# A change to a kernel

A Trainium2 kernel in raw Bass. Each change is traced through the code before it is run; then its result is given, and at the end why.

## The inputs

From the reference program:

~~~python
D_MODEL = 1024
BATCH = 1
SEQ = 256
DEPTH = 2
N_A_LAYERS = DEPTH // 2
N_B_LAYERS = DEPTH - N_A_LAYERS
D_RNN = D_MODEL
LRU_BLOCKS = 4
LRU_BLOCK_W = D_RNN // LRU_BLOCKS
CONV_W = 4
LRU_C = 8.0
N_HEADS = 8
HEAD_DIM = D_MODEL // N_HEADS
ROT_DIM = HEAD_DIM // 4
ROPE_THETA = 500000.0
MOBA_BLOCK = 256
MOBA_TOPK = 3
Q_CHUNK = 64
N_EXPERTS = 64
N_GROUPS = 8
TOPK_GROUPS = 4
TOPK_EXPERTS = 8
D_EXPERT = 256
D_SHARED = 256
ROUTED_SCALE = 2.5
MOE_ROW_BLOCK = 256
PLE_DIM = 256
DN_ALPHA = (2 * DEPTH) ** 0.25
DN_BETA = (8 * DEPTH) ** -0.25
LN_EPS = 1e-5
kernel_name = 'yoco_rglru_moba_moe_deepnorm'
~~~

The reference program's inputs, by name, type and shape:

~~~text
x: float32 [1, 256, 1024]
p: float32 [2, 1, 256, 256]
ln_g: float32 [2, 2, 1024]
ln_b: float32 [2, 2, 1024]
a_w_in: float32 [1, 1024, 2048]
a_b_in: float32 [1, 2048]
a_conv_w: float32 [1, 4, 1024]
a_conv_b: float32 [1, 1024]
a_gate_a_w: float32 [1, 4, 256, 256]
a_gate_a_b: float32 [1, 4, 256]
a_gate_i_w: float32 [1, 4, 256, 256]
a_gate_i_b: float32 [1, 4, 256]
a_lambda: float32 [1, 1024]
a_w_out: float32 [1, 1024, 1024]
kv_ln_g: float32 [1024]
kv_ln_b: float32 [1024]
w_kv: float32 [1024, 2048]
b_w_q: float32 [1, 1024, 1024]
b_w_o: float32 [1, 1024, 1024]
router_w: float32 [2, 1024, 64]
router_b: float32 [2, 64]
exp_w_gate: float32 [2, 64, 1024, 256]
exp_w_up: float32 [2, 64, 1024, 256]
exp_w_down: float32 [2, 64, 256, 1024]
sh_w_gate: float32 [2, 1024, 256]
sh_w_up: float32 [2, 1024, 256]
sh_w_down: float32 [2, 256, 1024]
ple_w: float32 [2, 256, 1024]
ple_gate_w: float32 [2, 1024, 1024]
~~~

## The kernel

This version passes the check below. Parts that the changes do not touch are left out, as marked.

~~~python
from contextlib import ExitStack
import numpy as np
import concourse.bass as bass
from concourse import mybir
F32 = mybir.dt.float32
F32R = mybir.dt.float32r
BF16 = mybir.dt.bfloat16
I32 = mybir.dt.int32
ALU = mybir.AluOpType
ACT = mybir.ActivationFunctionType
AX_X = mybir.AxisListType.X
P = 128
D = 1024
KC = D // P
T = 256
TC = T // P
HALF = 512
# ... lines 18 to 20 left out
NE, NG, EPG = 64, 8, 8
TOPG, TOPE = 4, 8
DE = 256
FC = DE // P
ROUTED_SCALE = 2.5
# ... lines 26 to 32 left out
CAP = 64
NJ = T // CAP
OVER = 32
NCOL = NJ * NE + 1
NOBLK = NJ * NE
# ... lines 38 to 40 left out
SHARED_AT = (10, 14)
SIZES = [0 if g in SHARED_AT else 4 if g in (4, 6, 8, 13, 19, 25) else 2 for g in range(26)]
GROUPS = len(SIZES)
HALVED = (3, 25)
STARTS = [sum(SIZES[:g]) for g in range(GROUPS + 1)]
TAIL = STARTS[GROUPS]
IN_GROUP = [g for g in range(GROUPS) for _ in range(SIZES[g])]
ITERS = GROUPS // 2
assert TAIL == NE - 4 and GROUPS % 2 == 0
def ring():
    slots, freed, freed_by = [1, 2, 3, 0, 5, 6], [], []
    for g in range(GROUPS):
        for p in range(STARTS[g], STARTS[g + 1]):
            if p >= RESIDENT:
                slots.append(freed[p - RESIDENT])
            freed.append(slots[p])
            freed_by.append(g)
        if g == SHARED_AT[1]:
# ... lines 59 to 64 stand in the diff
        if q >= TAIL or IN_GROUP[q] in HALVED:
            counts[q // 2 % 4] += 64 if q == RESIDENT else 32
            table[q // 2] = counts[q // 2 % 4]
    return table
GATE_UP = ("gu", "gu_rest")
SHARED_SLOT = 4
SLOT_OF, FREED_BY = ring()
SEVEN = ("mix0", "pg0", "keys0", "query0", "mix1", "pg1")
SUM_ORDER = {"mix": ("t1", "t2", "s1", "s2", "s4", "s3", "t3", "e", "t4"),
             "pg": ("t1", "t2", "s1", "s2", "s4", "s3", "t3", "t4"),
             "keys": ("t1", "t2", "s1", "s2", "s4", "s3", "t3", "t4"),
             "query": ("t1", "s1", "s2", "s4", "s3", "t2", "t3", "t4")}
FIRST_OUT = {"mix0": 1, "pg0": 2, "keys0": 5, "query0": 6, "mix1": 9, "pg1": 10}
assert FREED_BY[RESIDENT:RESIDENT + 2] == [0, 0]
REST = rest_counts()
assert sorted(SLOT_OF[TAIL:TAIL + 2]) == [0, 4] and sorted(SLOT_OF[TAIL + 2:]) == [5, 6]
TABLE = 4 + OVER + 8
NITER_MIN = 1
# ... lines 83 to 89 left out
GU = KC * 2 * DE
# ... lines 91 to 102 left out
def build(nc, xt_d, x_d, pt_d, cst_d, cstb_d, chan_d, rows_d, tab_d, win_d, gates_d, wout_d, shared_d,
          router_d, experts_d, ple_d, pgate_d, wkv_d, wq_d, wo_d, out_d):
    ctx = ExitStack()
    with ctx:
# ... lines 107 to 111 left out
        z = sb("z", [P, TC, D])
        lnp = sb("lnp", [P, 2, D])
        R = sb("scratch", [P, 3, KC, T])
        z_at, lnp_at, scratch_at = (base + i * TC * D * 4 for i in range(3))
        def split(name, shape, offset):
            return nc.alloc_sbuf_tensor_at(name, shape, F32R, offset=offset)
        x_res = sb("x_res", [P, TC, D])
        R2 = sb("scratch2", [P, R2_SIZE])
        xres_at, scratch2_at = base + 3 * TC * D * 4 + KC * T * 4 * 2, base + 4 * TC * D * 4 + KC * T * 4 * 2
# ... lines 121 to 150 left out
        x_hi = split("x_hi", [P, TC, D], z_at)
        x_lo = split("x_lo", [P, TC, D], lnp_at)
# ... lines 153 to 157 left out
        hT = cut(DE).rearrange("p (f s) -> p f s", f=FC)
        ohT = cut_split("onehot_T", [P, T])
        y_hi = split("y_hi", [P, D], xres_at)
        y_lo = split("y_lo", [P, D], xres_at + D * 4)
        wslot = sb("slot_weight", [P, 1])
        routw = flat[:, 4 * D:5 * D].rearrange("p (k e) -> p k e", k=KC)
        rt = flat[:, 5 * D:6 * D].rearrange("p (a c e) -> p a c e", a=8, c=TC)
        shT = flat[:, 4 * D + 2 * P:4 * D + 2 * P + TC * DE].rearrange("p (f c s) -> p f c s", f=FC, c=TC)
# ... lines 166 to 183 left out
        mwT = flat[:, 4 * D:4 * D + 2 * P]
# ... lines 185 to 193 left out
        SUM = [R2[:, i * HALF:i * HALF + HALF].rearrange("p (k s) -> p k s", k=4) for i in range(2)]
        SUM += [flat[:, 5 * D + i * HALF:5 * D + i * HALF + HALF].rearrange("p (k s) -> p k s", k=4) for i in range(2)]
        GSUM = SUM[:2] + [flat[:, 2 * D + i * HALF:2 * D + i * HALF + HALF].rearrange("p (k s) -> p k s", k=4)
                          for i in range(2)]
        joint = R2[:, 2 * HALF:3 * HALF]
        PS = ctx.enter_context(nc.psum_tensor("ps", [P, 8, HALF], F32))
# ... lines 200 to 209 left out
        def S(name):
            if name not in names:
                names[name] = sem(name)
            return names[name]
# ... lines 214 to 218 left out
        def E(s):
            if s == 5:
                return flat
            u = 15 if s == 6 else 3 * s
            return W[:, u:u + 3, :].rearrange("p a n -> p (a n)")
# ... lines 224 to 261 left out
        OUT_PIECES = ((0, 0, HALF), (0, HALF, HALF), (1, HALF, HALF), (1, 0, T), (1, T, T))
# ... lines 263 to 274 left out
        GATE_BANK = {"A": 0, "B": 2, "C": 1, "D": 3}
# ... lines 276 to 279 left out
        KQ_BANK = {"keys0": {"A": 0, "C": 1, "B": 2, "D": 3, "last": 2}, "query0": {"A": 4, "C": 5, "B": 6, "D": 7, "last": 6}}
# ... lines 281 to 283 left out
        KQ_JOINT = {"keys0": joint, "query0": flat[:, 3 * D:3 * D + HALF]}
# ... lines 285 to 297 left out
        def half(h):
            return slice(h * HALF, h * HALF + HALF)
        def own(c):
            return slice(c * P, c * P + P)
        def link(eng, s, counter, ins):
            counter[0] += 1
            ins.then_inc(s, 1)
# ... lines 305 to 307 left out
        def _(sp):
            def load(name, src):
                sp.dma_start(unit(name), src).then_inc(unit_sem[loaded_at[name][0]], 16)
            def gate_up(L, p, src):
                sp.dma_start(E(SLOT_OF[p])[:, 0:GU], src[:, 0:GU]).then_inc(S(f"gu{p // 2 % 4}_loaded_{L}"), 16)
            def gate_up_part(L, p, src, part, k0, k1):
                ks = slice(k0 * 2 * DE, k1 * 2 * DE)
                sp.dma_start(E(SLOT_OF[p])[:, ks], src[:, ks]).then_inc(S(f"{GATE_UP[part]}{p // 2 % 4}_loaded_{L}"), 16)
            def down(L, p, src):
                sp.dma_start(E(SLOT_OF[p])[:, GU:EXPERT], src[:, GU:EXPERT]).then_inc(S(f"down{p // 2 % 4}_loaded_{L}"), 16)
# ... lines 318 to 349 left out
            def expert_loop(L):
                for q in range(RESIDENT, TAIL, 2):
                    ps = range(q, q + 2)
                    if q == FIXED:
                        sp.wait_ge(S("ordered"), L + 1)
                    if q < FIXED:
                        weights = [experts_d[L, p] for p in ps]
                    else:
                        weights = [chosen(L, sp.value_load(order[0:1, L, p:p + 1], min_val=0, max_val=NE - 1)) for p in ps]
                    if q == RESIDENT:
                        sp.wait_ge(S("gu_quarter"), L + 1)
                        for p, w in zip(ps, weights):
                            gate_up_part(L, p, w, 0, 0, KC // 4)
                        sp.wait_ge(S(f"gu_front_{L}"), 1)
                        for p, w in zip(ps, weights):
                            gate_up_part(L, p, w, 1, KC // 4, KC // 2)
                        sp.wait_ge(S(f"gu_mm_{L}"), 1)
                        for p, w in zip(ps, weights):
                            gate_up_part(L, p, w, 1, KC // 2, KC)
                    elif IN_GROUP[q] in HALVED:
                        for p, w in zip(ps, weights):
                            sp.wait_ge(S(f"gu_front_{L}"), FREED_BY[p] + 1)
                            gate_up_part(L, p, w, 0, 0, KC // 2)
                        for p, w in zip(ps, weights):
                            sp.wait_ge(S(f"gu_mm_{L}"), FREED_BY[p] + 1)
                            gate_up_part(L, p, w, 1, KC // 2, KC)
                    else:
                        for p, w in zip(ps, weights):
# ... lines 378 to 382 left out
                    for p, w in zip(ps, weights):
# ... lines 384 to 387 left out
                with sp.Fori(0, n) as i:
                    for b in range(2):
                        ps = [sp.value_load(tab[0:1, L, 1, bass.ds(i * 4 + 2 * b + s, 1)], min_val=0, max_val=NE - 1)
                              for s in range(2)]
                        es = [sp.value_load(order[0:1, L, bass.ds(q, 1)], min_val=0, max_val=NE - 1) for q in ps]
                        freed = sp.value_load(tab[0:1, L, 2, bass.ds(i * 2 + b, 1)], min_val=1, max_val=4 * NE)
                        sp.wait_ge(S(f"gu_front_{L}"), freed)
                        for s in range(2):
                            gate_up_part(L, TAIL + 2 * b + s, chosen(L, es[s]), 0, 0, KC // 2)
                        sp.wait_ge(S(f"gu_mm_{L}"), freed)
                        for s in range(2):
                            gate_up_part(L, TAIL + 2 * b + s, chosen(L, es[s]), 1, KC // 2, KC)
                        freed = sp.value_load(tab[0:1, L, 3, bass.ds(i * 2 + b, 1)], min_val=1, max_val=4 * NE)
                        sp.wait_ge(S(f"down_mm_{L}"), freed)
                        for s in range(2):
                            down(L, TAIL + 2 * b + s, chosen(L, es[s]))
                sp.wait_ge(S(f"down_mm_{L}"), 2 * IN_GROUP[TAIL - 1] + 2)
                load(f"ple_{L}", ple_d[L])
                load(f"ln2_{L}", rows_d[(4 * L + 2) * D:(4 * L + 4) * D].rearrange("(a l) -> a l", a=1).broadcast_to([P, 2 * D]))
# ... lines 407 to 419 left out
            sp.wait_ge(S("down_mm_0"), last * 4 + (2 * GROUPS + 2))
# ... lines 421 to 426 left out
            sp.wait_ge(S("down_mm_0"), n * 4 + 2 * GROUPS)
# ... lines 428 to 460 left out
        def _(pe):
            def mm(out, lhsT, rhs, first, last, shared_bank=False):
                return nc.tensor.matmul(out, lhsT, rhs, start=first, stop=last, skip_group_check=shared_bank)
            def bank(b, n=HALF):
                return PS[:, b, 0:n]
            pe.wait_ge(S("pads0"), 1)
            for _ in range(5):
                mm(bank(0, T), z[:, 0, 0:P], z[:, 0, 0:T], True, True)
            for b in range(KC):
# ... lines 470 to 476 left out
                for k in range(KC):
# ... lines 478 to 481 left out
                    m = mm(bank(4 + b % 4, T), w[:, b % 2, k, :], xT[:, k, :], k == 0, k == KC - 1)
                m.then_inc(S("xb_mm"), 1)
            def gates(b):
# ... lines 485 to 491 left out
                for g in range(2):
                    w = unit(f"gates{g}").rearrange("p (n c d) -> p n c d", n=4, c=2)
                    for cc in range(2):
                        m = mm(PS[:, b % 4, g * T:g * T + T], w[:, n, cc, dc * P:dc * P + P],
                               xc[:, 2 * n + cc, :], cc == 0, cc == 1)
                m.then_inc(S("gate_mm"), 1)
            def y_block(b):
# ... lines 499 to 505 left out
                for k in range(KC):
                    m = mm(bank(4 + b % 4, T), w[:, b % 2, k, :], xT[:, k, :], k == 0, k == KC - 1)
# ... lines 508 to 513 left out
            def product(L, b, lhs, weight):
                for k in range(4):
                    m = mm(bank(b), lhs[:, k, :], weight[:, k, :], k == 0, k == 3)
                m.then_inc(S("mix_mm"), 1)
            def mix(L):
                A, C, B, E = (mix_bank(L, c, h) for c in range(TC) for h in range(2))
# ... lines 520 to 530 left out
                for k in range(4):
                    m = mm(bank(A), mix_lhs(L, 0, 1)[:, k, :], mix_weight(L, 1, 0)[:, k, :], False, k == 3, True)
                m.then_inc(S("mix_mm"), 1)
                pe.wait_ge(S("sums"), sums_at[f"mix{L}", "e"])
                for k in range(4):
                    m = mm(bank(C), SUM[3][:, k, :], mix_weight(L, 1, 1)[:, k, :], False, k == 3, True)
                m.then_inc(S("mix_mm"), 1)
                pe.wait_ge(S("sums"), sums_at[f"mix{L}", "t3"])
                product(L, E, SUM[2], mix_weight(L, 0, 1))
            def last_mix(L, i):
                if i == 0:
                    pe.wait_ge(S("sums"), sums_at[f"mix{L}", "t4"])
                for k in range(4):
                    m = mm(bank(6 + i, T), mix_lhs(L, 1, 1)[:, k, :], mix_weight(L, 0, 0)[:, k, i * T:i * T + T],
# ... lines 545 to 554 left out
            def ple(L, c, h):
                for k in range(2):
                    m = mm(bank(4 + 2 * c + h), ptk[:, k, own(c)], kmajor(f"ple_{L}")[:, k, half(h)], k == 0, k == 1)
                return m
            def moe(L):
                def router(c):
                    for k in range(KC):
                        if k % 4 == 0:
                            pe.wait_ge(S("xT_out"), 12 * L + 2 * c + k // 4 + 1)
                        m = mm(PS[:, 4 + 2 * c, 0:NE], xT[:, k, own(c)], routw[:, k, L * NE:L * NE + NE], k == 0, k == KC - 1)
                    m.then_inc(S("logit_mm"), 1)
                def residual(c, h):
                    mm(bank(2 * c + h), cst[:, C_AI:C_AI + P], x_res[:, c, half(h)], True, False, True)
                def sort():
                    pe.wait_ge(S("placed"), L + 1)
                    pe.wait_ge(S("rank_t_out"), L + 1)
                    for j in range(2):
                        mm(PS[:, 7, j * P:j * P + P], mwT[:, j * P:j * P + P], place, True, True)
                    mm(PS[:, 7, 2 * P:2 * P + NE], crep, place[:, 0:NE], True, True)
                    mm(PS[0:1, 7, 2 * P + NE:3 * P], cst[:, C_CM + 3:C_CM + 4], place[:, 0:NE], True, True
                       ).then_inc(S("sorted_mm"), 1)
                def gather(q, bank_no):
                    for kk in range(2):
                        k = 2 * q + kk
                        for j, part in enumerate((x_hi, x_lo)):
                            for c in range(TC):
                                m = mm(PS[:, bank_no, kk * 2 * P:(kk + 1) * 2 * P], part[:, c, k * P:k * P + P],
                                       oh[:, c, :], j == 0 and c == 0, j == 1 and c == TC - 1)
                    m.then_inc(S(f"gather_mm_{L}"), 1)
                def first_gather():
                    banks = (6, 5, 7)
                    def part(q, x, c, first):
                        for kk in range(2):
                            k = 2 * q + kk
                            m = mm(PS[:, banks[q], kk * 2 * P:(kk + 1) * 2 * P], x[:, c, k * P:k * P + P], oh[:, c, :],
                                   first and kk == 0, x is x_lo and c == TC - 1 and kk == 1, True)
# ... lines 591 to 606 left out
                def scatter(c):
                    for part in (y_hi, y_lo):
                        for h in range(2):
                            mm(bank(2 * c + h), ohT[:, own(c)], part[:, half(h)], False, False, True)
                def last_scatter(c, h):
                    mm(bank(2 * c + h), ohT[:, own(c)], y_hi[:, half(h)], False, False, True)
                    mm(bank(2 * c + h), ohT[:, own(c)], y_lo[:, half(h)], False, True, True).then_inc(S(f"summed_{L}"), 1)
# ... lines 614 to 625 left out
                for _ in range(3):
                    mm(bank(7), cst[:, C_AI:C_AI + P], x_res[:, 1, half(1)], True, True)
                pe.wait_ge(S("picked"), TC * (L + 1))
                for c in range(TC):
                    for cc in range(c + 1):
                        mm(PS[:, 5, c * NE:c * NE + NE], upper_b if cc == c else ones_b, selb[:, cc, 0, :],
                           cc == 0, cc == c).then_inc(S("rank_mm"), 1)
                for cc in range(TC):
                    mm(PS[:, 4, TC * NE:TC * NE + NE], ones_b, selb[:, cc, 0, :], cc == 0, cc == TC - 1)
                for cc in range(TC):
                    m = mm(PS[:, 4, 2 * P:3 * P], selb[:, cc, :, :].rearrange("p a e -> p (a e)"), ones_b,
                           cc == 0, cc == TC - 1)
                m.then_inc(S("rank_mm"), 1)
                residual(1, 1)
                first_gather()
                def overflow():
                    pe.wait_ge(S("over"), 1 * L + 1)
# ... lines 643 to 655 stand in the diff
                            gather(q, 6 + q % 2)
                    if shared:
                        arrived(pe, f"sh0_{L}")
                        arrived(pe, f"sh1_{L}")
                    at_once = 2 if by_pairs else len(slots)
                    for s0 in range(0, len(slots), at_once):
                        pairs = slice(s0 // 2, (s0 + at_once) // 2)
                        for j, n in loads[pairs]:
                            pe.wait_ge(S(f"gu{j}_loaded_{L}"), n)
                        for k in range(KC):
                            if first and k == KC // 2:
                                pe.wait_ge(S(f"gathered_{L}"), 4)
                                pe.wait_ge(S("counted"), L + 1)
                                nc.tensor.transpose(PS[:, 4, 0:P], mrep.rearrange("p c e -> p (c e)"), ident)
                                nc.tensor.transpose(PS[:, 4, P:2 * P], w8.rearrange("p c e -> p (c e)"), ident
                                                    ).then_inc(S("rank_t_mm"), 1)
                            if k == rest_at:
                                for j, n in rests[pairs]:
                                    pe.wait_ge(S(f"gu_rest{j}_loaded_{L}"), n)
                            if b == 0 and k % 2 == 0:
                                pe.wait_ge(S(f"gathered_{L}"), it * 4 + max(k // 2 + 1, 3 if own_gather else 1))
                            for s in range(s0, s0 + at_once):
                                r = b * P + s * rows
                                m = mm(PS[s * rows:s * rows + rows, 6, :], xg[:, k, r:r + rows],
                                       E(slots[s])[:, k * 2 * DE:(k + 1) * 2 * DE], k == 0, k == KC - 1, True)
                            if first and k == KC // 4 - 1:
                                m.then_inc(S("gu_quarter"), 1)
                            if k == KC // 2 - 1 and s0 + at_once == len(slots):
                                m.then_inc(S(f"gu_front_{L}"), 1)
                    m.then_inc(S(f"gu_mm_{L}"), 1)
# ... lines 686 to 698 stand in the diff
                            pe.wait_ge(S(f"gathered_{L}"), it * 4 + (3 + q))
                            gather(q, 2 + q)
                    pe.wait_ge(S(f"hidden_{L}"), g + 1)
# ... lines 702 to 715 stand in the diff
                    if shared:
                        arrived(pe, f"sh2_{L}")
                    pe.wait_ge(S(f"hidT_{L}"), g + 1)
                    if next_gather:
                        pe.wait_ge(S(f"gathered_{L}"), it * 4 + 8)
                    for h in range(2):
# ... lines 722 to 738 stand in the diff
                        overflow()
                pe.wait_ge(S("table"), L + 1)
                n = pe.value_load(tab[0:1, L, 0, TABLE - 1:TABLE], min_val=NITER_MIN, max_val=NITER_MAX)
# ... lines 742 to 757 stand in the diff
                stage = f"pg{L}"
                bank_of = GATE_BANK
                def product(b, lhs, weight, first=True):
                    for k in range(4):
                        m = mm(bank(bank_of[b]), lhs[:, k, :], weight[:, k, :], first and k == 0, k == 3, not first)
                    m.then_inc(S("pgate_mm"), 1)
                def last_product(i):
                    if i == 0:
                        pe.wait_ge(S("sums"), sums_at[stage, "t4"])
                        pe.wait_ge(S("gate_sum"), 4 * L + 1)
                    else:
                        pe.wait_ge(S("pgate"), 5 * L + 1)
                        if L == 0:
                            pe.wait_ge(S("gate_sum"), 4 * L + 2)
                    for k in range(4):
                        m = mm(bank(GATE_LAST[L][i], T), gate_lhs(1, 1)[:, k, :], gate_weight(L, 0, 0)[:, k, i * T:i * T + T],
                               k == 0, k == 3)
# ... lines 775 to 797 left out
                product("D", GSUM[2], gate_weight(L, 0, 1))
# ... lines 799 to 808 left out
            def project(lhs, name, c, h, b, done, ks=range(KC)):
                for k in ks:
                    m = mm(bank(b), lhs[:, k, own(c)], kmajor(f"{name}{k // 2}")[:, k % 2, half(h)], k == 0, k == KC - 1)
# ... lines 812 to 816 left out
            def kq_product(stage, b, lhs, weight, first=True):
                for k in range(4):
                    m = mm(bank(KQ_BANK[stage][b]), lhs[:, k, :], weight[:, k // 2, k % 2, :], first and k == 0, k == 3, not first)
                m.then_inc(S(KQ_MM[stage]), 1)
            def key_halves(j, front):
                cols = slice(0, T) if front else slice(T, 2 * T)
                lhs, weight = kq_lhs("keys0", 0, j), kq_weight("keys0", j, 0)
                for k in range(4):
                    m = mm(PS[:, 0 if front else 1, 0:T], lhs[:, k, :], weight[:, k // 2, k % 2, cols],
# ... lines 826 to 830 left out
            def middle_products(stage):
# ... lines 832 to 846 left out
                kq_product(stage, "D", GSUM[2], kq_weight(stage, 0, 1))
# ... lines 848 to 879 left out
            def head_scores(h):
# ... lines 881 to 883 left out
                mm(PS[:, b, 0:P], qT[:, h, 0:P], kT[:, h, 0:P], True, False, True)
                mm(PS[:, b, 0:P], ident_b, causal_b, False, True, True)
                mm(PS[:, b, P:3 * P], qT[:, h, P:T], kT[:, h, :], True, False, True)
                mm(PS[:, b, 2 * P:3 * P], ident_b, causal_b, False, True, True).then_inc(S("score_mm"), 1)
# ... lines 888 to 895 left out
            def head_values(h):
# ... lines 897 to 901 left out
                mm(PS[:, b, o:o + T], vt[:, 0, h * P:h * P + P], prT[:, h % 4, 0:T], True, False, True)
                mm(PS[:, b, o + P:o + T], vt[:, 1, h * P:h * P + P], prT[:, h % 4, T:3 * P], False, True, True
# ... lines 904 to 947 left out
        def _(act):
# ... lines 949 to 953 left out
            def load_norm(n):
                act.dma_start(lnp[:, :, :], rows_d[2 * n * D:2 * (n + 1) * D].rearrange("(a l e) -> a l e", a=1, l=2)
                              .broadcast_to([P, 2, D])).then_inc(S("norm_loaded"), 16)
# ... lines 957 to 967 left out
            act.dma_start(rb[:, :, :], rows_d[8 * D:8 * D + LAYERS * NE].rearrange("(a l e) -> a l e", a=1, l=LAYERS)
# ... lines 969 to 1000 left out
            def moe(L):
# ... lines 1002 to 1006 left out
                def scores(c):
                    act.wait_ge(S("logit_mm"), 2 * L + c + 1)
                    a(score[:, c, :], PS[:, 4 + 2 * c, 0:NE], ACT.Sigmoid).then_inc(S("scored"), 1)
                first_product(L)
                deviation(3 * L, 0)
                copy_xT(3 * L, 0, 4)
                rounded(0)
                deviation(3 * L, 1)
                scores(0)
                copy_xT(3 * L, 1, 6)
                rounded(1)
                scores(1)
                a(warm[:, 0:1], eps[:, 0:1], ACT.Silu)
                def gathered(q, bank_no):
                    a(xg[:, 2 * q:2 * q + 2, :].rearrange("p k s -> p (k s)"), PS[:, bank_no, :], ACT.Copy
                      ).then_inc(S(f"gathered_{L}"), 1)
                for q, b in enumerate((6, 5, 7, 4)):
                    act.wait_ge(S(f"gather_mm_{L}"), q + 1)
# ... lines 1025 to 1031 stand in the diff
                            gathered(q, 6 + q % 2)
                    act.wait_ge(S(f"gu_mm_{L}"), g + 1)
                    if not first:
                        act.wait_ge(S(f"hidden_{L}"), g)
                    a(sg, PS[:, 6, 0:DE], ACT.Silu).then_inc(S(f"silu_{L}"), 1)
                    if next_gather:
# ... lines 1038 to 1057 stand in the diff
            def fifth_gate_product(L):
                act.wait_ge(S("pgate_mm"), GATE * L + 3)
                a(z[:, 1, half(1)], PS[:, GATE_BANK["C"], :], ACT.Copy).then_inc(S("first_out"), 1)
            def gate(L, n):
                c, at, w = OUT_PIECES[n]
                if n == 0:
                    act.wait_ge(S("pgate_mm"), GATE * L + 2)
                    src = PS[:, GATE_BANK["A"], :]
                else:
                    act.wait_ge(S("gate_sum"), 4 * L + n)
                    src = z[:, c, at:at + w]
                a(z[:, c, at:at + w], src, ACT.Sigmoid).then_inc(S("pgate"), 1)
            def after(L):
                deviation(3 * L + 1, 0)
                copy_xT(3 * L + 1, 0, 0)
                deviation(3 * L + 1, 1)
                first_gate_product(L)
                copy_xT(3 * L + 1, 1, 2)
# ... lines 1076 to 1182 left out
        def _(dve):
            count = [0]
            def step(ins):
                link(dve, chain, count, ins)
# ... lines 1187 to 1202 left out
            for b in range(KC):
# ... lines 1204 to 1207 left out
                for k in range(1, 4):
                    w = chan[:, V_CW + 8 * k + b:V_CW + 8 * k + b + 1]
                    ins = v.scalar_tensor_tensor(xc[:, b, :], x4[:, k:k + T], w, xc[:, b, :], ALU.mult, ALU.add)
                    if k < 3:
                        step(ins)
                    else:
                        ins.then_inc(S("conv"), 1)
# ... lines 1215 to 1237 left out
            def recur(j):
# ... lines 1239 to 1243 left out
                for b in range(4 * j, 4 * j + 4):
                    ins = v.tensor_tensor_scan(xc[:, b, :], th[:, b, :], sq[:, b, :], 0.0, ALU.mult, ALU.add)
                step(ins)
# ... lines 1247 to 1261 left out
            def norm(q, c, out, src, z, gains, free=None, n=2):
                variance(q, c, n)
                v.scalar_tensor_tensor(z[:, c, :], src, mv[:, c, 0:1], gains[:, 0:D], ALU.subtract, ALU.mult
# ... lines 1265 to 1270 left out
                for h in range(2):
                    v.scalar_tensor_tensor(x_res[:, c, half(h)], z[:, c, half(h)], lnv[:, c, 1:2],
                                           gains[:, D + h * HALF:D + h * HALF + HALF], ALU.mult, ALU.add
# ... lines 1274 to 1295 left out
            def moe(L):
                z_in = (mixed, z)[L]
                A, C, B, E = (PS[:, mix_bank(L, c, h), :] for c in range(TC) for h in range(2))
# ... lines 1299 to 1319 left out
                step(added(z_in[:, 1, half(1)], z_in[:, 1, half(1)], E))
                step(added(z_in[:, 1, half(0)], z_in[:, 1, half(0)], E))
# ... lines 1322 to 1329 left out
                def route(c):
                    dve.wait_ge(S("scored"), 2 * L + c + 1)
                    step(v.tensor_tensor(choice[:, c, :], score[:, c, :], rb[:, L, :], ALU.add))
                    for g in range(NG):
                        ins = v.max(m8[:, c, g, :], choice[:, c, g * EPG:g * EPG + EPG])
                    step(ins)
# ... lines 1336 to 1355 left out
                def matches(out, ranks, count, rows):
                    return v.tensor_tensor(out.rearrange("p (s r) -> p s r", s=count),
                                           iota[:, 0:rows].unsqueeze(1).broadcast_to([P, count, rows]),
                                           ranks.unsqueeze(2).broadcast_to([P, count, rows]), ALU.is_equal)
# ... lines 1360 to 1374 left out
                for c in range(TC):
                    ins = v.tensor_scalar(w8[:, c, :], w8[:, c, :], wsum[:, c, 1:2], ROUTED_SCALE, ALU.mult, ALU.mult)
                ins.then_inc(S("counted"), 1)
# ... lines 1378 to 1384 left out
                def sorted_tables():
                    dve.wait_ge(S("sorted_mm"), L + 1)
                    for c in range(TC):
                        ins = v.tensor_tensor(rankt[:, c, 0:NOBLK].rearrange("p (j e) -> p j e", j=NJ),
# ... lines 1389 to 1395 left out
                    step(v.tensor_tensor(ovr[:, 0, :].rearrange("p (j e) -> p j e", j=NJ - 1),
                                         ovr[:, 1, 0:NE].unsqueeze(1).broadcast_to([P, NJ - 1, NE]),
                                         cst[:, C_OFF + NE:C_OFF + NOBLK].rearrange("p (j e) -> p j e", j=NJ - 1),
                                         ALU.is_gt))
                    step(v.tensor_tensor_scan(ovr[:, 1, :], onesr[:, :], ovr[:, 0, :], 0.0, ALU.mult, ALU.add))
                    step(v.scalar_tensor_tensor(ovr[:, 0, :], ovr[:, 1, :], cst[:, C_S1:C_S1 + 1], ovr[:, 0, :],
                                                ALU.is_equal, ALU.mult))
                    step(v.scalar_tensor_tensor(ovr[:, 0, :], ovr[:, 0, :], 1.0, cst[:, C_QM:C_QM + (NJ - 1) * NE],
                                                ALU.mult, ALU.mult, accum_out=ovs[:, 0:1]))
                    v.tensor_scalar(gtmp[:, 0, 2, :], cst[:, C_KK:C_KK + 8], ovr[:, 1, (NJ - 1) * NE - 1:(NJ - 1) * NE], None,
                                    ALU.is_lt).then_inc(S("over"), 1)
                    dve.wait_ge(S("over"), 1 * L + 1)
                    step(v.tensor_reduce(ovs[:, 1:2], gtmp[:, 0, 2, :], AX_X, ALU.add))
                    v.tensor_scalar(tab[0:1, L, 0, TABLE - 1:TABLE], ovs[0:1, 1:2], float(NITER_MIN), None, ALU.add)
                    v.tensor_scalar(tab[0:1, L, 0, TABLE - 2:TABLE - 1], ovs[0:1, 1:2], float(NITER_MIN - 1), None, ALU.add)
                def overflow_table():
                    dve.wait_ge(S("over_mm"), 1 * L + 1)
# ... lines 1413 to 1424 stand in the diff
                        gather_hots().then_inc(S(f"onehot_{L}"), 1)
                    dve.wait_ge(S(f"silu_{L}"), g + 1)
                    v.tensor_tensor(hh, sg, PS[:, 6, DE:2 * DE], ALU.mult).then_inc(S(f"hidden_{L}"), 1)
                    dve.wait_ge(S(f"turn_h_{L}"), g + 1)
                    v.tensor_copy(hT.rearrange("p f s -> p (f s)"), PS[:, 6, 0:DE]).then_inc(S(f"hidT_{L}"), 1)
# ... lines 1430 to 1441 stand in the diff
                    if first:
                        dve.wait_ge(S(f"gather_mm_{L}"), it * 4 + 4)
                        gather_hots().then_inc(S(f"onehot_{L}"), 1)
                def group_at(g):
                    start, size = (STARTS[g], SIZES[g]) if g < GROUPS else (TAIL + 2 * (g - GROUPS), 2)
                    return start, start + size, size, P // size if size else P
                def one_hots(out, c, g):
                    lo, hi, size, rows = group_at(g)
                    if size:
                        return matches(out, rankt[:, c, lo:hi], size, rows)
                    return v.tensor_scalar(out, ident, float(c == SHARED_AT.index(g)), None, ALU.mult)
                for g in range(GROUPS):
                    def hots():
                        for b in range(2):
                            for c in range(TC):
                                ins = one_hots(oh[:, c, b * P:b * P + P], c, g + 2 + b)
                        return ins
                    def weighted():
# ... lines 1460 to 1474 stand in the diff
                        overflow_table()
                dve.wait_ge(S("table"), 1 * L + 1)
                n = dve.value_load(tab[0:1, L, 0, TABLE - 1:TABLE], min_val=NITER_MIN, max_val=NITER_MAX)
                def column(row, at, top):
                    return dve.value_load(tab[0:1, L, row, bass.ds(at, 1)], min_val=0, max_val=top)
                with dve.Fori(0, n) as i:
                    for b in range(2):
                        def hots():
                            cols = [column(0, i * 4 + (4 + s), NOBLK) for s in range(4)]
                            for s in range(4):
                                for c in range(TC):
                                    ins = v.tensor_scalar(oh[:, c, s * CAP:s * CAP + CAP], iota,
                                                          rankt[:, c, bass.ds(cols[s], 1)], None, ALU.is_equal)
                            return ins
                        def weighted():
                            cols = [column(0, i * 4 + (2 * b + s), NOBLK) for s in range(2)]
                            ps = [column(1, i * 4 + (2 * b + s), NE - 1) for s in range(2)]
                            for s in range(2):
                                for c in range(TC):
                                    ins = v.tensor_scalar(ohw[:, c, s * CAP:s * CAP + CAP], iota,
# ... lines 1495 to 1501 stand in the diff
                c, at, w = OUT_PIECES[n]
                cols = slice(at, at + w)
                dve.wait_ge(S("pgate"), 5 * L + n + 1)
                step(v.tensor_tensor(z[:, c, cols], z[:, c, cols], PS[:, 4 + 2 * c + at // HALF, at % HALF:at % HALF + w], ALU.mult))
                v.tensor_tensor(x_res[:, c, cols], x_res[:, c, cols], z[:, c, cols], ALU.add).then_inc(S("x_out"), 1)
            def gate_sums(L):
                stage = f"pg{L}"
                a11, a21, a12, a22 = gate_lhs(0, 0), gate_lhs(1, 0), gate_lhs(0, 1), gate_lhs(1, 1)
                b12 = gate_weight(L, 0, 1)
                arrived(dve, f"pg0_{L}")
                arrived(dve, f"pg1_{L}")
                v.tensor_tensor(gate_sum(0), b12, gate_weight(L, 0, 0), ALU.subtract).then_inc(S("sums"), 1)
                arrived(dve, f"pg2_{L}")
                arrived(dve, f"pg3_{L}")
                dve.wait_ge(S("sums"), sums_at[stage, "t1"])
                v.tensor_tensor(gate_sum(1), gate_weight(L, 1, 1), gate_sum(0), ALU.subtract).then_inc(S("sums"), 1)
                dve.wait_ge(S("xT_out"), 12 * L + 4 + 4)
# ... lines 1519 to 1573 left out
            def joined_last(L):
                dve.wait_ge(S("pgate_mm"), GATE * L + 6)
                step(added(z[:, 1, half(0)], joint, PS[:, GATE_BANK["D"], :]))
                added(z[:, 1, half(1)], z[:, 1, half(1)], PS[:, GATE_BANK["D"], :]).then_inc(S("gate_sum"), 1)
# ... lines 1578 to 1655 left out
            def seventh_sums(stage):
                dve.wait_ge(S(KQ_MM[stage]), 6)
                step(added(tokm[:, 1, half(1)], tokm[:, 1, half(1)], PS[:, KQ_BANK[stage]["D"], :]))
                step(added(tokm[:, 1, half(0)], KQ_JOINT[stage], PS[:, KQ_BANK[stage]["D"], :]))
# ... lines 1660 to 1713 left out
def constants():
# ... lines 1715 to 1729 left out
    size = np.array([SIZES[IN_GROUP[q]] if q < TAIL else 2 for q in range(NE)])
    cap = P // size
    small_at = [q for q in range(NE) if size[q] == 4]
    large_at = [q for q in range(FIXED, NE) if size[q] != 4]
# ... lines 1734 to 1748 left out
    t[:, :, 0, 0:4] = TAIL + np.arange(4)
    t[:, :, 1, 0:4] = TAIL + np.arange(4)
    for i in range(NITER_MAX):
        for b in range(2):
            freed = GROUPS + 2 * (i - 1) + b + 1 if i else FREED_BY[TAIL + 2 * b + 1] + 1
# ... lines 1754 to 1758 left out
def kernel(x, p, ln_g, ln_b, a_w_in, a_b_in, a_conv_w, a_conv_b, a_gate_a_w, a_gate_a_b, a_gate_i_w,
# ... lines 1760 to 1778 left out
    gu = experts[..., :GU].reshape(LAYERS, NE, P, KC, 2, DE)
    gu[..., 0, :] = wg.reshape(LAYERS, NE, KC, P, DE).transpose(0, 1, 3, 2, 4)
    gu[..., 1, :] = wu.reshape(LAYERS, NE, KC, P, DE).transpose(0, 1, 3, 2, 4)
    experts[..., GU:].reshape(LAYERS, NE, P, FC, D)[...] = wd.reshape(LAYERS, NE, FC, P, D).transpose(0, 1, 3, 2, 4)
    shared = np.stack([np.concatenate([
        np.stack([chunks(np.asarray(sh_w_gate)[i]), chunks(np.asarray(sh_w_up)[i])], axis=2).reshape(P, GU),
# ... lines 1785 to 1787 left out
    rows = np.concatenate([np.stack([lg, lb], axis=2).reshape(-1), np.asarray(router_b).reshape(-1)])
    cst, cstb, tab = constants()
    feeds = {
# ... lines 1791 to 1794 left out
        "rows": rows, "tab": tab, "win": win.reshape(P, KC, UNIT).transpose(1, 0, 2), "gates": np.stack(gates),
        "wout": units(np.asarray(a_w_out)[0]),
        "shared": shared.reshape(LAYERS, P, 3, UNIT).transpose(0, 2, 1, 3),
# ... lines 1798 to 1800 left out
        "wkv": np.stack([units(kv[:, :D]), units(kv[:, D:])]), "wq": units(np.asarray(b_w_q)[0]),
# ... lines 1802 to 1809 left out
    args.append(nc.dram_tensor("out", (1, T, D), F32, kind="ExternalOutput").ap())
# ... lines 1811 to 1813 left out
~~~

## The check

Each version is built for the chip and then run in the instruction-level simulator with its race detector on. The run must end, and the outputs must be finite and agree with the reference within bounds. A version can fail by a data race, a semaphore race, a deadlock, NaN or inf, wrong values, a read of memory that it has not written, or a refusal by the build. The simulator fills memory that was never written with NaN and refuses most reads of bytes that still belong to an earlier tile.

## Change 1, to the kernel above

~~~diff
--- before.py
+++ after.py
@@ -59,6 +59,9 @@
             freed.append(SHARED_SLOT)
             freed_by.append(g)
     return slots + freed[TAIL - RESIDENT:NE - RESIDENT], [-1] * RESIDENT + freed_by[:NE - RESIDENT]
+def scattered(g):
+    return g - sum(shared < g for shared in SHARED_AT)
+SCATTERED = GROUPS - len(SHARED_AT)
 def rest_counts():
     counts, table = [0] * 4, {}
     for q in range(0, NE, 2):
@@ -643,13 +646,13 @@
                     pe.wait_ge(S(f"turned_{L}"), 4)
                     mm(PS[0:1, 7, 0:OVER], ovs[0:OVER, 0:1], ident[0:OVER, 0:OVER], True, True
                        ).then_inc(S("over_mm"), 1)
-                def expert_group(g, it, b, slots, loads, first=False, own_gather=False, next_gather=False,
-                                 shared=False, rests=(), rest_at=KC // 2, by_pairs=False):
+                def expert_group(g, it, b, slots, loads, rows_out, first=False, own_gather=False, next_gather=False,
+                                 shared=False, shared_before=False, rests=(), rest_at=KC // 2, by_pairs=False):
                     rows = P // len(slots)
                     if own_gather:
                         pe.wait_ge(S(f"onehot_{L}"), it + 1)
                         pe.wait_ge(S(f"hidT_{L}"), g)
-                        pe.wait_ge(S(f"turned_{L}"), g)
+                        pe.wait_ge(S(f"turned_{L}"), rows_out)
                         for q in range(4):
                             if q >= 2:
                                 pe.wait_ge(S(f"gathered_{L}"), it * 4 + (q - 1))
@@ -686,13 +689,13 @@
                     if first:
                         sort()
                     else:
-                        pe.wait_ge(S(f"y_out_{L}"), g * 2)
+                        pe.wait_ge(S(f"y_out_{L}"), rows_out * 2)
                     if next_gather:
                         pe.wait_ge(S(f"onehot_{L}"), it + 2)
                         gather(0, 4)
                         gather(1, 5)
-                    if not first:
-                        pe.wait_ge(S(f"turned_{L}"), g)
+                    if not first and not shared_before:
+                        pe.wait_ge(S(f"turned_{L}"), rows_out)
                         scatter(0)
                     if next_gather:
                         for q in (2, 3):
@@ -702,14 +705,14 @@
                     for f in range(FC):
                         m = nc.tensor.transpose(PS[:, 6, f * P:f * P + P], hh[:, f * P:f * P + P], ident)
                     m.then_inc(S(f"turn_h_{L}"), 1)
-                    if not first:
+                    if not first and not shared_before:
                         scatter(1)
                     def turn_weights():
                         pe.wait_ge(S(f"weighted_{L}"), g + 1)
                         for c in range(TC):
                             m = nc.tensor.transpose(PS[:, 7, (2 + c) * P:(3 + c) * P], ohw[:, c, :], ident)
                         m.then_inc(S(f"turn_mm_{L}"), 1)
-                    if not first:
+                    if not first and not shared:
                         turn_weights()
                     for j, n in loads:
                         pe.wait_ge(S(f"down{j}_loaded_{L}"), n)
@@ -722,17 +725,20 @@
                         for f in range(FC):
                             for s, slot in enumerate(slots):
                                 r = s * rows
-                                m = mm(PS[r:r + rows, 4 + h, :], hT[:, f, r:r + rows],
-                                       E(slot)[:, GU + f * D + h * HALF:GU + f * D + h * HALF + HALF],
-                                       f == 0, f == FC - 1, True)
+                                weight = E(slot)[:, GU + f * D + h * HALF:GU + f * D + h * HALF + HALF]
+                                if shared:
+                                    m = mm(bank(2 * SHARED_AT.index(g) + h), hT[:, f, :], weight, False, False, True)
+                                else:
+                                    m = mm(PS[r:r + rows, 4 + h, :], hT[:, f, r:r + rows], weight, f == 0, f == FC - 1, True)
                         m.then_inc(S(f"down_mm_{L}"), 1)
                     if first:
                         turn_weights()
                 for g in range(GROUPS):
                     ps = range(STARTS[g], STARTS[g + 1])
                     expert_group(g, g // 2, g % 2, [SLOT_OF[p] for p in ps] or [SHARED_SLOT],
-                                 [(p // 2 % 4, 32 * (p // 8) + 32) for p in ps[::2]], g == 0,
-                                 next_gather=g % 2 == 1 and g < GROUPS - 1, shared=SIZES[g] == 0,
+                                 [(p // 2 % 4, 32 * (p // 8) + 32) for p in ps[::2]], scattered(g), g == 0,
+                                 next_gather=g % 2 == 1 and g < GROUPS - 1, shared=g in SHARED_AT,
+                                 shared_before=g - 1 in SHARED_AT,
                                  rests=[(p // 2 % 4, REST[p // 2]) for p in ps[::2] if g in HALVED],
                                  rest_at=KC // 4 if g == IN_GROUP[RESIDENT] else KC // 2, by_pairs=g == GROUPS - 1)
                     if g == 3:
@@ -742,16 +748,17 @@
                 with pe.Fori(0, n) as i:
                     for b in range(2):
                         expert_group(i * 2 + (GROUPS + b), i + ITERS, b, SLOT_OF[TAIL + 2 * b:TAIL + 2 * b + 2],
-                                     [((TAIL // 2 + b) % 4, i * 32 + (32 * ((TAIL // 2 + b) // 4) + 32))], own_gather=b == 0,
+                                     [((TAIL // 2 + b) % 4, i * 32 + (32 * ((TAIL // 2 + b) // 4) + 32))],
+                                     i * 2 + (SCATTERED + b), own_gather=b == 0,
                                      rests=[((TAIL // 2 + b) % 4, i * 32 + REST[TAIL // 2 + b])])
-                pe.wait_ge(S(f"turned_{L}"), n * 2 + GROUPS)
-                pe.wait_ge(S(f"y_out_{L}"), n * 4 + (2 * GROUPS - 1))
+                pe.wait_ge(S(f"turned_{L}"), n * 2 + SCATTERED)
+                pe.wait_ge(S(f"y_out_{L}"), n * 4 + (2 * SCATTERED - 1))
                 for c in range(TC):
                     last_scatter(c, 0)
                 arrived(pe, f"ple_{L}")
                 pe.wait_ge(S("ple_in"), 16 * L + 16)
                 ple(L, 1, 0)
-                pe.wait_ge(S(f"y_out_{L}"), n * 4 + 2 * GROUPS)
+                pe.wait_ge(S(f"y_out_{L}"), n * 4 + 2 * SCATTERED)
                 for c in range(TC):
                     last_scatter(c, 1)
             def after(L):
@@ -1025,7 +1032,7 @@
                     gathered(q, b)
                 act.wait_ge(S("rank_t_mm"), L + 1)
                 a(mwT, PS[:, 4, 0:2 * P], ACT.Copy).then_inc(S("rank_t_out"), 1)
-                def expert_group(g, it, b, first=False, own_gather=False, next_gather=False):
+                def expert_group(g, it, b, rows_out, first=False, own_gather=False, next_gather=False, shared=False):
                     if own_gather:
                         for q in range(4):
                             act.wait_ge(S(f"gather_mm_{L}"), it * 4 + (1 + q))
@@ -1038,20 +1045,23 @@
                         for q in range(4):
                             act.wait_ge(S(f"gather_mm_{L}"), it * 4 + (5 + q))
                             gathered(q, 4 + q % 2)
-                    act.wait_ge(S(f"turned_{L}"), g + 1)
+                    if shared:
+                        return
+                    act.wait_ge(S(f"turned_{L}"), rows_out + 1)
                     for h in range(2):
                         act.wait_ge(S(f"down_mm_{L}"), g * 2 + h + 1)
                         a(y_hi[:, half(h)], PS[:, 4 + h, :], ACT.Copy, scale=wslot[:, 0:1]
                           ).then_inc(S(f"y_hi_{L}"), 1)
                 for g in range(GROUPS):
-                    expert_group(g, g // 2, g % 2, g == 0, next_gather=g % 2 == 1 and g < GROUPS - 1)
+                    expert_group(g, g // 2, g % 2, scattered(g), g == 0, next_gather=g % 2 == 1 and g < GROUPS - 1,
+                                 shared=g in SHARED_AT)
                     if g == 5:
                         act.wait_ge(S("table"), 1 * L + 1)
                         act.dma_start(ptk[:, :, :], pt_d[:, L]).then_inc(S("ple_in"), 16)
                 n = act.value_load(tab[0:1, L, 0, TABLE - 1:TABLE], min_val=NITER_MIN, max_val=NITER_MAX)
                 with act.Fori(0, n) as i:
                     for b in range(2):
-                        expert_group(i * 2 + (GROUPS + b), i + ITERS, b, own_gather=b == 0)
+                        expert_group(i * 2 + (GROUPS + b), i + ITERS, b, i * 2 + (SCATTERED + b), own_gather=b == 0)
             def first_gate_product(L):
                 act.wait_ge(S("pgate_mm"), GATE * L + 1)
                 a(joint, PS[:, GATE_BANK["A"], :], ACT.Copy).then_inc(S("first_out"), 1)
@@ -1413,12 +1423,12 @@
                     step(v.tensor_scalar(tab[0:1, L, 0, 4:4 + OVER], PS[0:1, 7, 0:OVER], float(NOBLK), None, ALU.add))
                     v.tensor_scalar(tab[0:1, L, 1, 4:4 + OVER], tab[0:1, L, 0, 4:4 + OVER], NE - 1, None,
                                     ALU.bitwise_and).then_inc(S("table"), 1)
-                def expert_group(g, it, first, gather_hots, weighted, hots_mid=False):
+                def expert_group(g, it, rows_out, first, gather_hots, weighted, hots_mid=False):
                     if gather_hots and not first and not hots_mid:
                         dve.wait_ge(S(f"gather_mm_{L}"), it * 4 + 4)
                         gather_hots().then_inc(S(f"onehot_{L}"), 1)
-                    if not first:
-                        dve.wait_ge(S(f"turn_mm_{L}"), g)
+                    if not first and weighted:
+                        dve.wait_ge(S(f"turn_mm_{L}"), rows_out)
                         weighted().then_inc(S(f"weighted_{L}"), 1)
                     if gather_hots and hots_mid:
                         dve.wait_ge(S(f"gather_mm_{L}"), it * 4 + 4)
@@ -1430,12 +1440,14 @@
                     if first:
                         sorted_tables()
                         weighted().then_inc(S(f"weighted_{L}"), 1)
-                    dve.wait_ge(S(f"turn_mm_{L}"), g + 1)
+                    if not weighted:
+                        return
+                    dve.wait_ge(S(f"turn_mm_{L}"), rows_out + 1)
                     v.tensor_reduce(wslot[:, 0:1], PS[:, 7, DE:DE + T], AX_X, ALU.max)
                     v.tensor_scalar(ohT[:, :], PS[:, 7, DE:DE + T], 0.0, None, ALU.is_gt
                                     ).then_inc(S(f"turned_{L}"), 1)
                     for h in range(2):
-                        dve.wait_ge(S(f"y_hi_{L}"), g * 2 + h + 1)
+                        dve.wait_ge(S(f"y_hi_{L}"), rows_out * 2 + h + 1)
                         v.scalar_tensor_tensor(y_lo[:, half(h)], PS[:, 4 + h, :], wslot[:, 0:1],
                                                y_hi[:, half(h)].bitcast(F32), ALU.mult, ALU.subtract
                                                ).then_inc(S(f"y_out_{L}"), 1)
@@ -1460,15 +1472,14 @@
                         lo, hi, size, rows = group_at(g)
                         for c in range(TC):
                             ins = one_hots(ohw[:, c, :], c, g)
-                        if not size:
-                            return ins
                         step(ins)
                         for c in range(TC):
                             ins = v.tensor_tensor(ohw[:, c, :].rearrange("p (s r) -> p s r", s=size),
                                                   ohw[:, c, :].rearrange("p (s r) -> p s r", s=size),
                                                   wgtt[:, c, lo:hi].unsqueeze(2).broadcast_to([P, size, rows]), ALU.mult)
                         return ins
-                    expert_group(g, g // 2, g == 0, hots if g % 2 == 0 else None, weighted)
+                    expert_group(g, g // 2, scattered(g), g == 0, hots if g % 2 == 0 else None,
+                                 None if g in SHARED_AT else weighted)
                     if g == 1:
                         overflow_blocks()
                     if g == 3:
@@ -1495,7 +1506,7 @@
                                                           rankt[:, c, bass.ds(cols[s], 1)],
                                                           wgtt[:, c, bass.ds(ps[s], 1)], ALU.is_equal, ALU.mult)
                             return ins
-                        expert_group(i * 2 + (GROUPS + b), i + ITERS, False, hots if b == 0 else None, weighted,
+                        expert_group(i * 2 + (GROUPS + b), i + ITERS, i * 2 + (SCATTERED + b), False, hots if b == 0 else None, weighted,
                                      hots_mid=True)
                 return n
             def gated(L, n):
~~~

### Trace

1. Hunks in order.
- Hunk 1 adds `scattered(g)` and `SCATTERED`, which is 26 - 2 = 24.
- Hunk 2 gives the PE `expert_group` the parameters `rows_out` and `shared_before`. The `turned_` wait under `own_gather` takes `rows_out`.
- Hunk 3 changes the PE `y_out_` wait to `rows_out * 2`. `scatter(0)` and its `turned_` wait are skipped when `first` or `shared_before`.
- Hunk 4 gives `scatter(1)` the same guard and skips `turn_weights()` for a shared group. `weighted_` and `turn_mm_` stand in its context.
- Hunk 5 sends the shared down product to banks 0/1 (g=10) and 2/3 (g=14), with start False. The group calls pass the new arguments.
- Hunk 6 changes the dynamic PE calls and the tail waits to `SCATTERED`.
- Hunks 7 and 8 alter ACT: the `turned_` wait takes `rows_out + 1`, and shared groups return early.
- Hunks 9 and 10 alter DVE: a shared group has `weighted` None, with no `weighted_`, `turned_` or `y_out_` increments, and `rows_out` is used in `turn_mm_` and `y_hi_`.
- Hunks 11 and 12 alter the DVE calls and remove `if not size: return ins`.

2. Values of `scattered`. The sum counts shared groups below g. For g=0..10 it gives 0..10. For g=11 it gives 10, for 14 it gives 13, for 15 it gives 13, for 25 it gives 23. In the loop it is `i * 2 + (SCATTERED + b)`, so 24 comes first. It is therefore the number of non-shared groups before g, which is the right base for any semaphore that shared groups skip.

3. Shared group 10 on PE: does the scatter of group 9 still happen? `shared_before` is `9 in SHARED_AT`, False. The wait is `turned_` >= 10 and `y_out_` >= 20. DVE has run groups 0..9, so it has issued 10 and 20. Both waits can be met, and both scatters run.

4. Shared down product in group 10. `mm(bank(2 * 0 + h), hT[:, f, :], weight, False, False, True)` takes 128 slots by 512 columns into one bank, which fits. The one-hot is `float(c == SHARED_AT.index(g))`, so the slots are the tokens of chunk 0, and banks 0/1 hold chunk 0 as in `scatter(c)`. Start False accumulates where the written bits are set. The Trainium skill's PSUM page says a matmul without `first_mm` adds there. The earlier `residual` writes used start True, and the group 0..9 scatters already accumulate on these banks. The wait for `hT` is `hidT_` >= g+1, which DVE increments for every group. `hidT_` is issued before `if not weighted: return`, so the wait is met.

5. Banks 4/5 between groups 9 and 12. Group 10 writes neither, since its shared down product goes to banks 0/1 and `next_gather` needs an odd g. Group 11 gathers into 4 and 5 after `y_out_` >= 20, when the last readers of group 9's products are done. That wait was met already in group 10. No conflict shows here.

6. ACT in group 10. It waits for `gu_mm_` and `hidden_`, increments `silu_`, then returns. `silu_`, `hidden_`, `turn_h_` and `hidT_` still advance once per group, so their g-based waits are consistent. `y_hi_` advances only in non-shared groups, and DVE waits `rows_out * 2 + h + 1`: for g=11 that is 21 and 22, which are the next increments after 20. Consistent. `down_mm_` is still incremented twice in shared groups, so SP's counts and ACT's `g * 2 + h + 1` hold.

7. `turn_mm_`. PE increments it in `turn_weights()`, now only in non-shared groups. DVE at g=11 waits `turn_mm_` >= 10 before rewriting `ohw`; groups 0..9 supply 10. After the hidden copy it waits for 11, which needs group 11's own `turn_weights()`.

8. `weighted_`. Who increments it, and what does PE wait for? DVE increments it in `weighted().then_inc(S(f"weighted_{L}"), 1)`, under `if not first and weighted:` or, for g=0, under `if first:`. Groups 0..9 give 10. Group 10 passes `None if g in SHARED_AT else weighted`, so it adds nothing. Group 11 adds one, giving 11. PE's side is a context line left as it was: `pe.wait_ge(S(f"weighted_{L}"), g + 1)`. Its `g` is the parameter of `expert_group`, called with the loop's `g`. At g=11 the wait is for 12.

9. Can a 12th increment arrive? The next one is in DVE's group 12, at the `weighted()` of that call. Before it, in group 11, DVE stands at `dve.wait_ge(S(f"turn_mm_{L}"), rows_out + 1)`, which is 11. PE raises `turn_mm_` to 11 only by `m.then_inc(S(f"turn_mm_{L}"), 1)` at the end of `turn_weights()` for g=11, behind its wait for 12. The two waits form a cycle: PE needs DVE's group 12, DVE needs PE's group 11. PE does reach that point: in group 11 `not first and not shared` is true, and the transposes of `hh` stand before it. DVE reaches its wait too, since `turn_h_` 12 is incremented before `turn_weights()`.

10. Check of earlier trips: g=0 waits 1 after `sorted_tables()` and gets it; g=5 waits 6 and gets 6; g=9 waits 10 and gets 10; g=10 skips the call. The first miss is g=11 of layer 0. From g=15 the gap would be two, and in the loop the wait `i * 2 + (GROUPS + b) + 1` starts at 27 against 25 increments.

11. Remaining places. The tail waits `n * 2 + SCATTERED` and `n * 4 + 2 * SCATTERED` match the totals of `turned_` and `y_out_`. With size 0 `weighted` is no longer called, so the removed `return ins` leaves no use of size 0 in `rearrange`. ACT in group 11 stops at `turned_` >= 11, which also depends on the blocked PE.

12. Weighing. The shared accumulation into banks 0..3 traces cleanly, and the renumbered waits on `turned_`, `y_out_`, `y_hi_` and `turn_mm_` agree with their increments. The one counter left in the old numbering, `weighted_`, is waited for at 12 when only 11 can come. This holds on every schedule, in the first layer, before any output. The forecast is a deadlock in group 11, with PE on `weighted_0` and DVE on `turn_mm_0`.

Verdict before the run: it deadlocks (chance of passing: 2 in 100).

### Result

The version deadlocked.

~~~text
DeadlockException: Deadlock detected!
simulate(): machine quiescent with 21 timeline(s) still parked — deadlock:
  core 0 I-11688: parked on SemWait { wait: SyncWait { sync_type: semaphore, id: 96, ant_name: Some("barrier_Pool_Activation_PE_DVE_SP_gather"), wait_mode: sem_ge_imm, wait_value: Some(4), wait_reg: None }, receive_overhead_ns: 8 }
  core 0 I-11766: parked on SemWait { wait: SyncWait { sync_type: semaphore, id: 146, ant_name: Some("down_mm_0"), wait_mode: sem_ge_imm, wait_value: Some(24), wait_reg: None }, receive_overhead_ns: 0 }
  core 0 I-4239: parked on SemWait { wait: SyncWait { sync_type: semaphore, id: 206, ant_name: Some("weighted_0"), wait_mode: sem_ge_imm, wait_value: Some(12), wait_reg: None }, receive_overhead_ns: 29 }
  core 0 I-8174: parked on SemWait { wait: SyncWait { sync_type: semaphore, id: 209, ant_name: Some("turned_0"), wait_mode: sem_ge_imm, wait_value: Some(11), wait_reg: None }, receive_overhead_ns: 4 }
  core 0 I-9556: parked on SemWait { wait: SyncWait { sync_type: semaphore, id: 207, ant_name: Some("turn_mm_0"), wait_mode: sem_ge_imm, wait_value: Some(11), wait_reg: None }, receive_overhead_ns: 7 }
[cut]
~~~

## Trying a fix

Steps 8 and 9 found it: PE parks on `weighted_0` at 12, DVE on `turn_mm_0` at 11. `weighted_` was left in the group numbering. Its wait inside `turn_weights()` must count non-shared groups, as `rows_out + 1`; this also mends the loop's waits.

~~~diff
--- before.py
+++ after.py
@@ -709,5 +709,5 @@
                         scatter(1)
                     def turn_weights():
-                        pe.wait_ge(S(f"weighted_{L}"), g + 1)
+                        pe.wait_ge(S(f"weighted_{L}"), rows_out + 1)
                         for c in range(TC):
                             m = nc.tensor.transpose(PS[:, 7, (2 + c) * P:(3 + c) * P], ohw[:, c, :], ident)
~~~

Group 11 now waits for 11, group 15 for 14 and the first loop group for 25, each supplied by its own `weighted()`. DVE cannot add the next count until `turn_mm_` follows this wait, so no count is raced. The remaining risk is what the deadlock hid: the direct accumulation into banks 0 to 3, or an ordering in the later groups. The other printed counts agree, so a pass is likely. Chance of passing: 90 in 100.

The patched version passed the check.

The run confirms that the count was the only fault the check meets: the groups after 11, the direct sums into banks 0 to 3 and the output values pass too (not run on a chip). The patch cures the fault. It adds no wait and gives up no overlap or part of the change, since each wait for `weighted_` now asks for its own group's increment. The printed code shows no other place to mend.

## Why change 1 failed

The rule is semaphore arithmetic from the code: a wait has to count in the numbering of the increments it waits for. Before the change every group incremented `weighted_`, the shared ones included, so `g + 1` was the right count. The Trainium skill's page on debugging hangs lists unsatisfiable semaphore waits among the usual causes of a hang, so a chip would hang too (not run).

The trace in hindsight. Steps 8 and 9 decided it, and they hold. Recounted, step 10 holds as well: at group 15 the wait is 16 against 14 increments, and the loop's first wait is 27 against 25. The clean closings in steps 3 to 7, such as the accumulation into banks 0 to 3, were tested by the deadlocked run only as far as group 11, and no output was compared there; they agree with the patched version, which passed and differs in the `weighted_` wait alone. The waits and increments of the cycle stand in printed lines; SP's counts in step 6 rest partly on left-out ones.

To carry over. When a change lets some loop trips skip an increment, list every wait on each skipped semaphore, unchanged context lines inside nested helpers included, and recount its value at the first trip after a skipped one.
